# A change to a kernel

A Trainium2 kernel in Tile. Each change is traced through the code before it is run; then its result is given, and at the end why.

## The inputs

From the reference program:

~~~python
D_MODEL = 1024
BATCH = 1
SEQ = 256
DEPTH = 1
D_MIX = D_MODEL
D_LRU = D_MIX // 2
D_ATTN = D_MIX - D_LRU
N_LRU_BLOCKS = 8
LRU_BLOCK = D_LRU // N_LRU_BLOCKS
CONV_WIDTH = 4
LRU_C = 8.0
N_HEADS = 8
HEAD_DIM = D_ATTN // N_HEADS
MOBA_BLOCK = 256
MOBA_TOPK = 3
Q_CHUNK = 32
REL_BUCKETS = 32
REL_MAX_DIST = 128
N_GROUPS = 4
EXPERTS_PER_GROUP = 8
N_EXPERTS = N_GROUPS * EXPERTS_PER_GROUP
EXPERT_TOPK = 2
D_EXPERT = 256
MOE_ROWS = 128
LN_EPS = 1e-5
DEEPNORM_ALPHA = (2.0 * DEPTH) ** 0.25
DEEPNORM_BETA = (8.0 * DEPTH) ** -0.25
N_MOD = 6
D_IN_PROJ = 2 * D_LRU + 3 * D_ATTN
kernel_name = 'hymba_rglru_moba_hmoe_deepnorm_layer'
~~~

The reference program's inputs, by name, type and shape:

~~~text
x: float32 [1, 256, 1024]
c: float32 [1, 1024]
w_ada: float32 [1, 1024, 6144]
b_ada: float32 [1, 6144]
w_in: float32 [1, 1024, 2560]
conv_w: float32 [1, 4, 512]
conv_b: float32 [1, 512]
w_gate_a: float32 [1, 8, 64, 64]
b_gate_a: float32 [1, 8, 64]
w_gate_x: float32 [1, 8, 64, 64]
b_gate_x: float32 [1, 8, 64]
lru_lambda: float32 [1, 512]
rel_bias: float32 [32, 8]
norm_lru_g: float32 [1, 512]
norm_attn_g: float32 [1, 512]
w_out: float32 [1, 1024, 1024]
ln1_g: float32 [1, 1024]
ln1_b: float32 [1, 1024]
w_router_group: float32 [1, 1024, 4]
b_router_group: float32 [1, 4]
w_router_expert: float32 [1, 1024, 32]
b_router_expert: float32 [1, 32]
w1: float32 [1, 32, 1024, 256]
w3: float32 [1, 32, 1024, 256]
w2: float32 [1, 32, 256, 1024]
ln2_g: float32 [1, 1024]
ln2_b: float32 [1, 1024]
~~~

## The kernel

This version passes the check below. Parts that the changes do not touch are left out, as marked.

~~~python
import math
from contextlib import ExitStack
import numpy as np
import concourse.bass as bass
import concourse.tile as tile
from concourse import mybir
from concourse._compat import with_exitstack
F32 = mybir.dt.float32
F32R = mybir.dt.float32r
BF = mybir.dt.bfloat16
I32 = mybir.dt.int32
U32 = mybir.dt.uint32
AF = mybir.ActivationFunctionType
OP = mybir.AluOpType
AX = mybir.AxisListType
PSUM = bass.MemoryType.PSUM
DRAM = bass.MemoryType.DRAM
S, D = 256, 1024
H, DH = 8, 64
NE, DE = 32, 256
KD = D // 128
EPS = 1e-5
ALPHA = 2.0 ** 0.25
LRU_C = 8.0
# ... lines 25 to 27 left out
NS, RS = 4, 9
# ... lines 29 to 37 left out
        self.cols, self.at, self.n = [], {}, 0
# ... lines 39 to 42 left out
        self.at[name] = (self.n, a.shape[1])
# ... lines 44 to 57 left out
def shape_constants(k):
# ... lines 59 to 70 left out
    k.put("flim", np.tile([FO[c] + FW[c] * FN[c] for c in range(3)], (128, 1)))
    at = [(c, FO[c] + FW[c] * j) for c in range(3) for j in range(FN[c])]
# ... lines 73 to 75 left out
    k.put("feid", t)
    k.put("fcls", m.reshape(128, -1))
    k.put("fiota", np.tile(512 * (p // 32 + 1) + p % 32, (128, 1)))
def pack_inputs(i):
    a = Pack()
    a.put("c", i["c"].reshape(128, KD))
    a.put("ident", np.eye(128))
    a.put("bcol", i["b_ada"].reshape(48, 128).T)
    p = np.arange(128)
    a.put("iota", np.tile(p, (128, 1)))
    a.put("slot", p[:, None] + 128 * (np.arange(NU) - UA)[None, :])
# ... lines 87 to 94 left out
    a.put("lcol", np.concatenate([i["ln1_g"].reshape(128, KD), i["ln1_b"].reshape(128, KD)], 1))
# ... lines 96 to 111 left out
    rb = np.concatenate([i["rel_bias"], np.full((1, H), NEG, np.float32)], 0)
    rb = np.ascontiguousarray(np.concatenate([buckets(), rb], 1).astype(np.float32))
    return a, b, wg, rb, np.ascontiguousarray(ln)
PAR = {"cw": 0, "cb": 16, "ba": 20, "bx": 24, "lam": 28, "gl": 32, "ga": 36}
# ... lines 116 to 123 left out
def layer(ctx: ExitStack, tc: tile.TileContext, at_a, at_b, x, w_ada, b_ada, w_in, w_out, w1, w3, w2,
          pack_a, pack_b, w_gate, rb, ln, out, dbg=None):
    nc = tc.nc
    te, ve, se, ge, sy = nc.tensor, nc.vector, nc.scalar, nc.gpsimd, nc.sync
    dbg = dbg or {}
    def dump(name, ap):
        if name in dbg:
            sy.dma_start(dbg[name], ap)
    cst = ctx.enter_context(tc.tile_pool(name="cst", bufs=1))
    drm = ctx.enter_context(tc.tile_pool(name="drm", bufs=1, space=DRAM))
    ctx.enter_context(tc.manual_schedule())
    psc = ctx.enter_context(ExitStack())
    psa = psc.enter_context(tc.tile_pool(name="psa", bufs=1, space=PSUM, reuse_waits="tile"))
    psp = psc.enter_context(tc.tile_pool(name="psp", bufs=3, space=PSUM, reuse_waits="tile"))
    psx_ = ctx.enter_context(ExitStack())
    psx = psx_.enter_context(tc.tile_pool(name="psx", bufs=4, space=PSUM, side="right", reuse_waits="tile"))
    chain = ctx.enter_context(ExitStack())
    tmp = chain.enter_context(tc.tile_pool(name="tmp", bufs=2, side="right", reuse_waits="tile"))
    ch = chain.enter_context(tc.tile_pool(name="ch", bufs=1, side="right", reuse_waits="tile"))
    rowp = ctx.enter_context(tc.tile_pool(name="rowp", bufs=1, reuse_waits="tile"))
    xa = rowp.tile([128, 2048], F32, name="xa")
    xb_ = rowp.tile([128, 2048], F32, name="xb")
    mox = ctx.enter_context(tc.tile_pool(name="mox", bufs=1))
    front = ctx.enter_context(ExitStack())
    misc = front.enter_context(tc.tile_pool(name="mis", bufs=1, reuse_waits="tile")).tile([128, 4096], F32, name="misc")
    early = ctx.enter_context(ExitStack())
    split_pool = early.enter_context(tc.tile_pool(name="spl", bufs=1, reuse_waits="tile"))
    ul = split_pool.tile([128, 2, KD, 256], F32R, name="ul")
    arena = cst.tile([128, 24576], F32, name="arena")
    X = arena[:, 20480:24576]
    def slot(i):
        return arena[:, i * 4096:(i + 1) * 4096]
    def t4(i):
        return X[:, i * 1024:(i + 1) * 1024].rearrange("p (a b) -> p a b", a=4)
    turn = [0]
    def bank(pool=None):
        turn[0] += 1
        return (pool or (psx, psp)[turn[0] % 2]).tile([128, 512], F32, name="b")
    def abank():
        return psa.tile([128, 512], F32, name="a")
    xt = ch.tile([128, 2, D], F32, name="xt")
# ... lines 165 to 168 left out
    def A(name):
        o, w = at_a[name]
        return pka[:, o:o + w]
    def K(name, rows=128):
        o, w = at_b[name]
        return pkb[:rows, o:o + w]
    def P(name, m, n=1):
        o = at_a["par"][0] + PAR[name] + m
        return pka[:, o:o + n]
    ada = w_ada[0].rearrange("(p k) n -> p k n", k=KD)
    win = w_in[0].rearrange("(k p) n -> p k n", p=128)
    wov = w_out[0].rearrange("(k p) n -> p k n", p=128)
    def load(s, src):
        n, w = src.shape[1:]
        t = (slot(s) if isinstance(s, int) else s).rearrange("p (k n) -> p k n", k=n)
        for h in range(2):
            q = slice(h * n // 2, (h + 1) * n // 2)
            sy.dma_start(t[:, q], src[:, q])
        return t
    def load_vec(v, q, s):
        return load(s, ada[:, 4 * q:4 * q + 4, v * D:(v + 1) * D])
    def load_ada(g, q, s):
        return load(s, ada[:, 2 * q:2 * q + 2, g * 2048:(g + 1) * 2048])
    def load_win(j, s):
        return load(s, win[:, :, j * 512:(j + 1) * 512])
    def load_wo(j, s):
        return load(s, wov[:, 4 * j:4 * j + 4])
    se.dma_start(pka, pack_a)
    rbt = misc[:NB + 1, 3072:3464]
    sy.dma_start(xt[:, 0], x[0, 0:128])
    se.dma_start(rbt, rb)
# ... lines 200 to 208 stand in the diff
    negh = cst.tile([128, 2], F32, name="negh")
    ve.memset(negh, -0.5)
    ones32 = ch.tile([128, 32], F32, name="ones32")
    ve.memset(ones32, 1.0)
    avg = ch.tile([128, 1], F32, name="avg")
    ve.memset(avg, 1.0 / (32 * 512))
    inv32 = ch.tile([128, 1], F32, name="inv32")
    ve.memset(inv32, 1.0 / 32)
    onesf = ch.tile([128, 128], F32, name="onesf")
    ge.memset(onesf, 1.0)
    oneb = ch.tile([128, 128], BF, name="oneb")
    ge.memset(oneb, 1.0)
# ... lines 221 to 235 stand in the diff
    ve.tensor_mul(sil, sil, A("c"))
    cd = ch.tile([128, KD, 32], F32, name="cd")
    ve.tensor_copy(cd, sil[:, :, None].to_broadcast([128, KD, 32]))
    sel4 = ident[:, 0:128:32]
    pv = bank(psp)
    te.matmul(pv[:H, :384], rbt[:, 384:392], rbt[:, 0:384], start=True, stop=True)
# ... lines 242 to 287 stand in the diff
            for j in range(4):
                te.matmul(pa[32 * j:32 * j + 32, 0:256], cd[:, k], V1[v, k // 4][:, k % 4, j * 256:(j + 1) * 256],
# ... lines 290 to 302 stand in the diff
    def ahead(n):
        while len(split) < min(n, len(units)):
            w, k, scale = units[len(split)]
            t = split_pool.tile([128, 2, 512], F32R, name="w", bufs=4)
            if scale is None:
                se.activation(t[:, 0], w[:, k], AF.Copy)
                ve.tensor_sub(t[:, 1], w[:, k], t[:, 0])
            else:
                se.activation(t[:, 0], w[:, k], AF.Copy, scale=scale[:, k:k + 1])
                ve.scalar_tensor_tensor(t[:, 1], w[:, k], scale[:, k:k + 1], t[:, 0], op0=OP.mult, op1=OP.subtract)
            split.append(t)
# ... lines 314 to 325 stand in the diff
            if after:
# ... lines 327 to 333 stand in the diff
    p = vec_cols(0)
    ahead(9)
    W["q"] = load_win(2, 3)
    sy.dma_start(wgt, w_gate)
    ge.memset(brows[:, 0], 0.0)
    sy.dma_start(brows[0:128:32, 0], b_ada[4:8])
    AD[1, 0] = load_ada(1, 0, 1)
    ve.tensor_add(mod1[:, 0], p, A("bcol")[:, 0:8])
    shd = misc[:, 3072:3328].rearrange("p (k n) -> p k n", k=KD)
    ve.tensor_copy(shd, mod1[:, 0, :, None].to_broadcast([128, KD, 32]))
    def u_part(k):
        se.activation(ul[:, 0, k], nT[:, k], AF.Identity, scale=mod1[:, 1, k:k + 1], bias=mod1[:, 0, k:k + 1])
        (ge if k % 2 else ve).tensor_scalar(nT[:, k], nT[:, k], mod1[:, 1, k:k + 1], mod1[:, 0, k:k + 1], op0=OP.mult,
                                            op1=OP.add)
        ve.tensor_sub(ul[:, 1, k], nT[:, k], ul[:, 0, k])
    u_part(0)
    u_part(1)
    pb = bank(psx)
    for k in range(KD):
        j = k % 4
        te.matmul(pb[32 * j:32 * j + 32], shd[:, k], W["x"][:, k], start=(k < 4), stop=(k >= 4), skip_group_check=True,
                  tile_position=(0, 32 * j))
    W["k"] = load_win(3, 2)
    sy.dma_start(T, bass.AP(tensor=vrd.tensor, offset=vrd.offset, ap=[[1, 128], [384, H], [1, 256]]))
# ... lines 358 to 361 left out
    def shift(m):
        se.activation(xl[:, m], half(px, m), AF.Identity, bias=xb[:, m:m + 1])
    def conv(m):
        se.activation(xc[:, m], xl[:, m], AF.Identity, scale=P("cw", 12 + m), bias=P("cb", m))
        for j in range(1, 4):
            ve.scalar_tensor_tensor(xc[:, m, j:], xl[:, m, :S - j], P("cw", (3 - j) * 4 + m), xc[:, m, j:],
                                    op0=OP.mult, op1=OP.add)
    def after_y(k):
# ... lines 370 to 373 left out
        elif k == 2:
            pb2 = bank(psp)
# ... lines 376 to 378 left out
        elif k < 7 and k > 2:
# ... lines 380 to 382 left out
    rows_of(W["q"])
    py = proj_T(8, psx, after_y)
    W["v"] = load_win(4, 0)
    gy = nx[:, 1].rearrange("p (m t) -> p m t", m=4)
# ... lines 387 to 389 left out
    ge.tensor_copy(trib, K("before"))
    prior = misc[:, 1792:1857]
    over = misc[:NE, 3456:3520].rearrange("p (a b) -> p a b", a=2)
    def compare_priors():
        row, col = prior[:, :NE], prior[:NE, 2 * NE:]
        ve.tensor_add(row, A("prow")[:, :NE], A("prow")[:, NE:])
        ve.tensor_add(col, A("pcol")[:NE, 0:1], A("pcol")[:NE, 1:2])
        ve.tensor_scalar(over[:, 0], row[:NE], col, None, op0=OP.is_lt)
        ve.scalar_tensor_tensor(over[:, 1], row[:NE], col, K("before")[:NE, :NE], op0=OP.is_equal, op1=OP.mult)
        ve.tensor_add(over[:, 0], over[:, 0], over[:, 1])
    def rank_priors():
        p = bank(psx)
        te.matmul(p[:, :NE], onesf[:NE], over[:, 0], start=True, stop=True)
        ve.tensor_copy(prior[:, NE:2 * NE], p[:, :NE])
    def early_experts():
        row, rank = prior[:, :NE], prior[:, NE:2 * NE]
        ve.tensor_scalar(stat, rank, RS - 0.5, 32.0, op0=OP.is_gt, op1=OP.mult)
        ve.scalar_tensor_tensor(stat, rank, RS + NS - 0.5, stat, op0=OP.is_lt, op1=OP.mult)
        ve.tensor_scalar(e32, rank, 32.0, -32.0 * RS - 128.0 * UA, op0=OP.mult, op1=OP.add)
        ve.tensor_scalar(row, rank, 0.5, 64.0, op0=OP.is_lt, op1=OP.mult)
        ve.tensor_add(cap, stat, row)
        ve.tensor_scalar(row, rank, 1.5, 64.0, op0=OP.is_lt, op1=OP.mult)
        ve.tensor_add(cap, cap, row)
        ve.scalar_tensor_tensor(row, rank, float(NS + 1), row, op0=OP.add, op1=OP.mult)
        ve.tensor_scalar(v512, rank, 2.0, 2.0 * (1 - RS), op0=OP.mult, op1=OP.add)
        ve.tensor_mul(v512, v512, stat)
        ve.tensor_add(v512, v512, row)
        ve.tensor_scalar(v512, v512, 8.0, None, op0=OP.mult)
        ve.tensor_scalar(sel[:, 3], cap, -1.0, None, op0=OP.mult)
        ve.tensor_copy(dat[:, :, 0], K("foff"))
        eid = ch.tile([128, NS + 2], F32, name="eids")
        for j in range(NS + 2):
            ve.scalar_tensor_tensor(row, rank, float(RS + j if j < NS else j - NS), K("e"), op0=OP.is_equal, op1=OP.mult,
                                    accum_out=eid[:, j:j + 1])
        ve.tensor_scalar(eos, eid, 128.0, None, op0=OP.mult)
# ... lines 425 to 430 left out
    eos = ch.tile([128, NS + 2], I32, name="eos")
    dat = ch.tile([128, 3, NE + 1], F32, name="dat")
    def ada_mm(g, q, pt):
        for k in range(2):
            for j in range(4):
                te.matmul(pt[32 * j:32 * j + 32], cd[:, 2 * q + k], AD[g, q][:, k, j * 512:(j + 1) * 512],
                          start=(q == 0 and k == 0), stop=(q == 3 and k == 1), skip_group_check=True, tile_position=(0, 32 * j))
# ... lines 438 to 441 left out
    def vec_mm(v, q, pt):
        o = (v - 4) * 256
        for k in range(4):
            for j in range(4):
                te.matmul(pt[32 * j:32 * j + 32, o:o + 256], cd[:, 4 * q + k], V1[v, q][:, k, j * 256:(j + 1) * 256],
                          start=(q + k == 0), stop=(v == 4 and q == 1 and k == 3), skip_group_check=True,
                          tile_position=(0, 32 * j))
    def vec_rows(v, pt):
        o = (v - 4) * 256
        r = misc[:, 1536:1792] if v == 4 else tmp.tile([128, 256], F32, name="row", bufs=1)
# ... lines 452 to 458 left out
    def after_q(k):
        if k == 0:
            conv(3)
        elif k == 1:
            compare_priors()
        elif k == 3:
            pg = [[], []]
            for m in range(4):
                for g in range(2):
                    if m % 2 == 0:
                        pg[g].append(bank(psx))
                    te.matmul(half(pg[g], m), wg[:, m, g], xc[:, m], start=True, stop=True)
            for m in range(4):
                se.activation(tha[:, m], half(pg[0], m), AF.Tanh, scale=0.5, bias=hb[:, m:m + 1])
                se.activation(thx[:, m], half(pg[1], m), AF.Tanh, scale=0.5, bias=hb[:, 4 + m:5 + m])
        elif k == 5:
            exps(0)
            exps(1)
        elif k == 6:
# ... lines 478 to 480 left out
        elif k == 7:
            rank_priors()
    def exps(m):
        se.activation(av[:, m], tha[:, m], AF.Exp, scale=cs[:, 0, m:m + 1], bias=cs[:, 0, m:m + 1])
    def tanhs(m):
        se.activation(tv[:, m], tha[:, m], AF.Tanh, scale=cs[:, 1, m:m + 1], bias=cs[:, 1, m:m + 1])
    def after_k(k):
# ... lines 488 to 490 left out
        elif k == 1:
            tanhs(1)
            tanhs(2)
        elif k == 2:
            tanhs(3)
            ve.scalar_tensor_tensor(a2, a2, 1.0, tv, op0=OP.add, op1=OP.mult)
        elif k == 3:
            se.activation(a2, a2, AF.Sqrt, scale=0.25)
        elif k == 4:
            ve.tensor_mul(thx, thx, a2)
        elif k == 5:
            for m in range(4):
                ve.tensor_tensor_scan(hs[:, m], av[:, m], thx[:, m], 0.0, op0=OP.mult, op1=OP.add)
        elif k == 7:
            ve.tensor_mul(hs, hs, gy)
    def mod2_out(rows, i):
        t = drm.tile(list(rows.shape), F32, name=f"mod2d{i}")
        sy.dma_start(t, rows)
        return t
    def mod2_in(t, i):
        sy.dma_start(mod2p[:, i], t.rearrange("a n -> (a n)").rearrange("(p k) -> p k", k=KD))
# ... lines 512 to 520 left out
    se.activation(qh[0], pq[0], AF.Copy, scale=DH ** -0.5)
    ve.tensor_scalar(qh[1], pq[1], DH ** -0.5, None, op0=OP.mult)
    ada_mm(1, 1, pa1)
    V1[4, 0] = load_vec(4, 0, 4)
# ... lines 525 to 533 left out
    V1[4, 1] = load_vec(4, 1, 3)
# ... lines 535 to 544 left out
    def scores_mm(i, b, pools=(None, None)):
        n, w = (2, 256) if i else (4, 128)
        for o in range(2):
            SC[i, b + o] = bank(pools[o])
        for c in range(n):
            for o in range(2):
                h = heads(i, b + o)[c]
                m, r = h // 2, (h % 2) * 64
                te.matmul(SC[i, b + o].rearrange("p (a b) -> p a b", a=n)[:, c], qT[r:r + 64, m, i * 128:(i + 1) * 128],
                          kT[r:r + 64, m, 256 - w:256], start=True, stop=True, tile_position=(r, 0))
    def scores(i, b):
# ... lines 556 to 558 left out
        s = tmp.tile([128, 512], F32, name="s")
        z = tmp.tile([128, 12], F32, name="z")
# ... lines 561 to 563 left out
        ve.tensor_reduce(z[:, 0:n], s3, axis=AX.X, op=OP.max, negate=True)
        for c in range(n):
            se.activation(s3[:, c], s3[:, c], AF.Exp, bias=z[:, c:c + 1], accum_out=z[:, 4 + c:5 + c])
    turns = [0]
    def norm(i, b):
        s3, z = AT[i, b]
        n, w = s3.shape[1:]
        ve.reciprocal(z[:, 8:8 + n], z[:, 4:4 + n])
        at = turns[0] % 2 * 512
# ... lines 573 to 576 left out
    def pt(i, b):
        sn, at = AT[i, b]
        n, w = sn.shape[1:]
        p = bank()
# ... lines 581 to 587 left out
    def pv_mm(i, g):
        n = 2 if i else 4
        p = bank()
        for c in range(n):
            for j in range(4 // n):
                for s in range(2):
                    h = heads(i, 2 * g + s)[c]
                    te.matmul(p[s * 64:s * 64 + 64, c * 128:c * 128 + 128], V[:, j, h * 64:(h + 1) * 64],
                              AT[i, 2 * g + s][:, (j * n + c) * 128:(j * n + c) * 128 + 128], start=(j == 0),
                              stop=(j == 4 // n - 1), skip_group_check=True, tile_position=(0, 64 * s))
        m0, o = 2 * g, i * 128
        q = p[:, 0:n * 128].rearrange("p (m t) -> p m t", m=n)
        se.activation(sqa[:, m0:m0 + n, o:o + 128], q, AF.Square)
        for m in range(n):
            se.activation(mT[:, 4 + m0 + m, o:o + 128], q[:, m], AF.Copy, scale=P("ga", m0 + m))
    V = xb_[:, 0:1024].rearrange("p (i d) -> p i d", i=2)
    sqa = t4(3)
    pvv = [bank(psp) for _ in range(2)]
    def v_part(k):
        ahead(32 + k + 4)
        t = split[32 + k]
        for i in range(2):
            for wa, ua in parts3:
                te.matmul(pvv[i], ul[:, ua, k, i * 128:(i + 1) * 128], t[:, wa], start=(k + wa + ua == 0),
                          stop=(k == KD - 1 and wa == 1))
    def rms_rows(sq, pool=None):
        w = sq.shape[2]
        p = bank(pool)
        for m in range(4):
            te.matmul(p[32 * m:32 * m + 32, :w], ones32, sq[:, m], start=True, stop=True, skip_group_check=True,
                      tile_position=(0, 32 * m))
        row = tmp.tile([128, 256], F32, name="row", bufs=1)[:, :w]
        se.activation(row, p[:, :w], AF.Copy)
        return row
    def rms_cols(row, r, pool=None):
        n = r.shape[1]
        p2 = bank(pool)
        for i in range(n):
            te.matmul(p2[:, i:i + 1], row[:, i * 128:(i + 1) * 128], avg, start=True, stop=True)
        rstd_of(r, p2[:, :n])
    def wo_mm(i, h, part, pool=None):
        p = bank(pool)
# ... lines 630 to 634 left out
    def base(i, h):
        p = wo_mm(i, h, 0)
        sl = slice(h * 512, (h + 1) * 512)
        t = tmp.tile([128, 512], F32, name="s")
        ve.scalar_tensor_tensor(t, p, rl[:, i:i + 1], g1b[:, sl], op0=OP.mult, op1=OP.mult)
        ve.scalar_tensor_tensor(xt[:, i, sl], xt[:, i, sl], ALPHA, t, op0=OP.mult, op1=OP.add)
    g1b = xb_[:, 1024:2048]
    for h in range(2):
        ge.partition_broadcast(g1b[:, h * 512:(h + 1) * 512], rows1[32 * h:32 * h + 1])
    rl = ch.tile([128, 2], F32, name="rl")
    ra = ch.tile([128, 2], F32, name="ra")
# ... lines 646 to 648 left out
    scores_mm(0, 0, (psx, psx))
# ... lines 650 to 652 left out
    row = rms_rows(sqt, psx)
    ahead(40)
# ... lines 655 to 657 left out
    V1[5, 0] = load_vec(5, 0, 0)
    rms_cols(row, rl, psx)
    for k in range(5, KD):
# ... lines 661 to 664 left out
    late = ctx.enter_context(tc.tile_pool(name="lat", bufs=1, reuse_waits="tile"))
    last = late.tile([128, 4096], F32, name="last")
    V1[5, 1] = load_vec(5, 1, last)
    merge = ctx.enter_context(ExitStack())
    merge_pool = merge.enter_context(tc.tile_pool(name="mrg", bufs=1, reuse_waits="tile"))
    mT = merge_pool.tile([128, 8, 256], F32, name="mT")
    lnb = merge_pool.tile([128, 2, D], F32, name="lnb")
    for m in range(4):
        ve.tensor_scalar(mT[:, m], hs[:, m], P("gl", m), None, op0=OP.mult)
    sy.dma_start(lnb.rearrange("p i d -> p (i d)"), bass.AP(tensor=ln.tensor, offset=ln.offset, ap=[[0, 128], [1, 2 * D]]))
    pa2 = abank()
    ex = {"w1": w1[0].rearrange("e (p k) f -> (e p) (k f)", k=KD), "w3": w3[0].rearrange("e (p k) f -> (e p) (k f)", k=KD),
          "w2": w2[0].rearrange("e (p k) f -> (e p) (k f)", k=2)}
    srows = []
    def load_static(e, part):
# ... lines 680 to 682 left out
        src = ex[("w1", "w3", "w2")[part]][bass.ds(srows[e], 128)]
        sy.dma_start(place[e][1] if part == 2 else place[e][0][:, part * 2048:(part + 1) * 2048], src)
    w2_at = [arena[:, o:o + 2048] for o in (8192, 10240, 4096, 6144, 20480, 22528)]
    place = [(slot(4), w2_at[0]), (slot(3), w2_at[1]), (slot(0), w2_at[2]), (last, w2_at[3]), (misc, w2_at[4])]
# ... lines 687 to 689 left out
    wr = K("wr").rearrange("p (k e) -> p k e", k=KD)
    wsh = t4(1).rearrange("p a b -> p (a b)")[:, 0:KD * 108].rearrange("p (k e) -> p k e", k=KD)
    x2, n2 = xt, nx
# ... lines 693 to 696 left out
    ve.tensor_scalar(aid, ident, ALPHA, None, op0=OP.mult)
    def bn(i, src):
        st = tmp.tile([128, 2, 6], F32, name="bst")
        mv = tmp.tile([128, 2], F32, name="bmv", bufs=4)
        for h in range(2):
            ve.bn_stats(st[:, h], src[:, h * 512:(h + 1) * 512])
        return st, mv
    def bn_end(st, mv):
        rs = tmp.tile([128, 1], F32, name="brs", bufs=4)
        ve.bn_aggr(mv, st)
        rstd_of(rs, mv[:, 1:2])
        return mv, rs
    def z_start():
        return tmp.tile([128, 2, 6], F32, name="bst"), tmp.tile([128, 2], F32, name="bmv", bufs=4)
    def z_half(i, h, b, st, mv):
        sl = slice(h * 512, (h + 1) * 512)
        t = tmp.tile([128, 512], F32, name="s")
        ve.scalar_tensor_tensor(t, b, ra[:, i:i + 1], g1b[:, sl], op0=OP.mult, op1=OP.mult)
        ve.tensor_add(xt[:, i, sl], xt[:, i, sl], t)
        ve.bn_stats(st[:, h], xt[:, i, sl])
    def x2_of(i, mv, rs):
        for h in range(2):
            sl = slice(h * 512, (h + 1) * 512)
            ve.scalar_tensor_tensor(n2[:, i, sl], xt[:, i, sl], mv[:, 0:1], lnb[:, 0, sl], op0=OP.subtract, op1=OP.mult)
# ... lines 721 to 730 stand in the diff
        return zT
    def raw_mm(i, zT):
        p = bank(psp)
        for k in range(KD):
            te.matmul(p[:, 0:36], zT[:, k], wsh[:, k, 0:36], start=(k == 0), stop=(k == KD - 1))
        return p
    def raw_end(i, p, st):
        mv, rs = st
        t = tmp.tile([128, 36], F32, name="lgr")
        ve.scalar_tensor_tensor(t, crow[:, 0:36], mv[:, 0:1], p[:, :36], op0=OP.mult, op1=OP.add)
        ve.scalar_tensor_tensor(t, t, rs, crow[:, 72:108], op0=OP.mult, op1=OP.add)
        return t
    def logits(i, t, st):
        mv, rs = st
        ve.scalar_tensor_tensor(t, crow[:, 36:72], mv[:, 0:1], t, op0=OP.mult, op1=OP.add)
        ve.scalar_tensor_tensor(lg[:, i, 0:36], t, rs, crow[:, 108:144], op0=OP.mult, op1=OP.add)
    def cols_of(v):
        return v[:, :, None].to_broadcast([128, KD, 36])
    wsd = ch.tile([128, KD, 36], F32, name="wsd")
    wsum = ch.tile([128, 144], F32, name="wsum")
    def constants():
        ve.tensor_tensor(wsh[:, :, 36:72], wr, cols_of(mod2p[:, 1]), op=OP.mult)
        ve.tensor_tensor(wsh[:, :, 0:36], wsh[:, :, 36:72], cols_of(A("lcol")[:, 0:8]), op=OP.mult)
        ve.tensor_tensor(wsh[:, :, 72:108], wsh[:, :, 36:72], cols_of(A("lcol")[:, 8:16]), op=OP.mult)
        ve.tensor_reduce(wsum[:, 0:108], wsh.rearrange("p k e -> p e k"), axis=AX.X, op=OP.add)
    def constants_mm():
        p = bank(psp)
        te.matmul(p[:, 0:108], onesf, wsum[:, 0:108], start=True, stop=True)
        se.activation(crow[:, 0:72], p[:, 0:72], AF.Copy, scale=-1.0)
        se.activation(crow[:, 72:108], p[:, 72:108], AF.Copy)
    def constants_shift():
        ve.tensor_tensor(wsd, wr, cols_of(mod2p[:, 0]), op=OP.mult)
        ve.tensor_reduce(wsum[:, 108:144], wsd.rearrange("p k e -> p e k"), axis=AX.X, op=OP.add)
    def constants_shift_mm():
        p = bank(psp)
        te.matmul(p[:, 0:36], onesf, wsum[:, 108:144], start=True, stop=False)
        te.matmul(p[:, 0:36], onesf[0:1], K("br", 1), start=False, stop=True)
# ... lines 768 to 774 left out
    def top(i):
        ve.max(sm[:, i], lg[:, i, NE:40])
        ve.max_index(gi[:, i], sm[:, i], lg[:, i, NE:40])
        ve.tensor_scalar(mk[:, i], K("grp"), gi[:, i, 0:1], NEG, op0=OP.not_equal, op1=OP.mult)
# ... lines 779 to 781 left out
        for k in range(2):
            ve.tensor_scalar(om[:, k, i], K("e"), ei[:, i, k:k + 1], None, op0=OP.is_equal)
# ... lines 784 to 796 left out
    row = rms_rows(sqa[:, :, 0:128])
# ... lines 798 to 802 left out
    rms_cols(row, ra[:, 0:1])
# ... lines 804 to 806 left out
    scores_mm(1, 2, (psp, psp))
    scores(1, 2)
    bs = [wo_mm(0, h, 1, psx) for h in range(2)]
# ... lines 810 to 819 left out
    pv_mm(1, 0)
    vec_mm(5, 1, pa2)
    for j in range(4):
        te.matmul(pa2[32 * j:32 * j + 32, 256:512], ident[:, 32 * j:32 * j + 1].to_broadcast([128, 32]), brows[:, 1, 256:512],
                  start=False, stop=True, skip_group_check=True, tile_position=(0, 32 * j))
    row3 = cd.rearrange("p k n -> p (k n)")
    se.activation(row3, pa2[:, 256:512], AF.Copy)
    statics((3, 0), (3, 1))
    pt(1, 2)
    norm(1, 3)
    base(1, 0)
    zT0 = raw_T(0)
    x2_of(0, *lnst[0])
    pt(1, 3)
    st0 = bn_end(*bn(0, x2[:, 0]))
    constants_shift_mm()
# ... lines 836 to 849 stand in the diff
        se.activation(n2[:, i].rearrange("p (k q) -> p k q", k=KD), x2[:, i].rearrange("p (q k) -> p k q", k=KD),
                      AF.Identity, scale=rs, bias=nmr[:, i:i + 1])
    norms(0, *st0)
    sl4 = mox.tile([128, 3, 2, 2], F32, name="sl4")
    s2 = ch.tile([128, 2, NE], F32, name="s2")
    omv = ch.tile([128, 2, 2, NE], F32, name="omv")
    ohs = wsd.rearrange("p k e -> p (k e)")[:, 0:256].rearrange("p (i t) -> p i t", i=2)
    def early_slots(i, ranks):
        ve.tensor_add(s2[:, i], ranks, v512)
        ve.tensor_mul(omv[:, :, i], om[:, :, i], s2[:, i:i + 1].to_broadcast([128, 2, NE]))
        ve.tensor_reduce(sl4[:, 0, :, i], omv[:, :, i], axis=AX.X, op=OP.add)
        ve.tensor_scalar(ohs[:, i], K("fiota"), sl4[:, 0, 0, i:i + 1], None, op0=OP.is_equal)
        ve.scalar_tensor_tensor(ohs[:, i], K("fiota"), sl4[:, 0, 1, i:i + 1], ohs[:, i], op0=OP.is_equal, op1=OP.add)
    def early_rows(i):
        for k in range(KD):
            te.matmul(pgs[k // 4][:, k % 4 * 128:k % 4 * 128 + 128], n2[:, i, k * 128:(k + 1) * 128], ohs[:, i],
                      start=(i + k % 4 == 0), stop=(i == 1), skip_group_check=True)
    te.matmul(pl0[:, 64:96], trib, mb[:, 0], start=True, stop=True)
    bs.append(wo_mm(1, 1, 1, psx))
    zs = z_start()
    z_half(1, 0, bs[0], *zs)
    early_slots(0, pl0[:, 64:96])
    pgs = [bank(psp) for _ in range(2)]
    early_rows(0)
    statics((2, 2), (3, 2))
    z_half(1, 1, bs[1], *zs)
    lnst.append(bn_end(*zs))
    nhl = []
    def high_part(i):
        nhl.append(rowp.tile([128, 2, D], F32R, name=("xa", "xb")[i]))
        se.activation(nhl[i][:, 0], n2[:, i], AF.Copy)
# ... lines 881 to 892 stand in the diff
    for j in range(4):
        te.matmul(acc[1][j // 2][:, j % 2 * 256:j % 2 * 256 + 256], ident[:, 32 * j:32 * j + 1].to_broadcast([128, 128]), row3,
                  start=True, stop=True)
    acc_init(0, 1)
    for h in range(2):
        se.activation(g2b[:, h * 512:(h + 1) * 512], acc[1][h], AF.Copy)
    x2_of(1, *lnst[1])
    st1 = bn(1, x2[:, 1])
    st1 = bn_end(*st1)
    t1 = raw_end(1, pl1, lnst[1])
    norms(1, *st1)
    merge.close()
    fifth = ctx.enter_context(tc.tile_pool(name="fif", bufs=1, reuse_waits="tile")).tile([128, 4096], F32, name="fifth")
    place.append((fifth, w2_at[5]))
    statics((4, 2), (5, 0), (5, 1), (5, 2))
# ... lines 908 to 914 left out
    p = bank(psp)
# ... lines 916 to 924 left out
    gw = mox.tile([128, 2, 2], F32, name="gw")
    gt = ch.tile([128, 2, 8], F32, name="gt")
    ns = ch.tile([128, NE], F32, name="ns")
    gr = ch.tile([128, 4 * NE + 3], F32, name="gr")
    inc = ch.tile([128, 3, NE + 1], F32, name="inc")
    g4 = gr[:, 0:4 * NE].rearrange("p (c e) -> p c e", c=4)
    def c3(name):
        return K(name).rearrange("p (c e) -> p c e", c=3)
    cls = ch.tile([128, 3, NE], F32, name="cls")
    jnk = ch.tile([128, 3, NE], F32, name="jnk")
    eid = ch.tile([128, 2], F32, name="eid")
    eof = mox.tile([128, 2], I32, name="eof")
    eng_sp = mybir.EngineType.SP
    at_of = {}
    def bring(c, ks, to):
        for k in ks:
            if (c, k) not in at_of:
                r = sum(FN[:c]) + k
                at_of[c, k] = nc.values_load(eof[r:r + 1, 0:1], engines=[eng_sp], min_val=0, max_val=(NE - 1) * 128)
        return [(at_of[c, k], q) for k, q in zip(ks, to)]
    def bring_all(l, halves=False):
        for part, name in enumerate(("w1", "w3")):
            for row, q in l:
                sy.dma_start(place[q][0][:, part * 2048:(part + 1) * 2048], ex[name][bass.ds(row, 128)])
        for cols in (slice(0, 512), slice(512, 1024)) if halves else (slice(0, 1024),):
            for row, q in l:
                sy.dma_start(place[q][1].rearrange("p (j n) -> p j n", j=2)[:, :, cols],
                             ex["w2"][bass.ds(row, 128)].rearrange("p (j n) -> p j n", j=2)[:, :, cols])
    early_slots(1, rk[:, 1])
    ve.tensor_sub(ns, n_all, cap)
    ve.tensor_tensor(g4, ns[:, None, :].to_broadcast([128, 4, NE]), K("fthr").rearrange("p (c e) -> p c e", c=4), op=OP.is_gt)
    ve.tensor_sub(cls, g4[:, 0:3], g4[:, 1:4])
# ... lines 957 to 968 stand in the diff
    se.activation(gs[:, 2], gs[:, 2], AF.Exp)
    warm = ch.tile([128, 1], F32, name="warm")
    se.activation(warm, ones32[:, 0:1], AF.Silu)
    kept_d = drm.tile([128, 9 * NE], F32, name="keptd")
    se.dma_start(kept_d, keepers.rearrange("p c e -> p (c e)"))
    early_rows(1)
    xs0 = x2[:, 0].rearrange("p (k t) -> p k t", k=KD)
    for k in range(KD):
        q, sc, sh = pgs[k // 4][:, k % 4 * 128:k % 4 * 128 + 128], mod2p[:, 1, k:k + 1], mod2p[:, 0, k:k + 1]
        if k > 3:
# ... lines 979 to 984 stand in the diff
                for o, w, q in groups:
                    te.matmul(ph[o:o + w, a * 256:(a + 1) * 256], xs[:, k, o:o + w],
                              place[q][0].rearrange("p (a k f) -> p a k f", a=2, k=KD)[:, a, k], start=(k == 0),
                              stop=(k == KD - 1), skip_group_check=True, tile_position=(0, o))
    first = [(32 * g, 32, g) for g in range(4)]
    ph0 = abank()
    products(ph0, first, xs0)
    ge4 = ch.tile([128, 2, NE], F32, name="ge4")
    ve.tensor_mul(sel[:, 0:3], cls, inc[:, :, 0:NE])
    ve.tensor_reduce(ns, sel.rearrange("p c e -> p e c"), axis=AX.X, op=OP.add)
    ve.tensor_tensor(ge4, rkc[:, 0:2], cap[:, None, :].to_broadcast([128, 2, NE]), op=OP.is_ge)
    ve.tensor_tensor(s2, rkc[:, 0:2], ns[:, None, :].to_broadcast([128, 2, NE]), op=OP.add)
    ve.tensor_mul(s2, s2, ge4)
    ve.tensor_mul(omv, om, s2[:, None].to_broadcast([128, 2, 2, NE]))
    ve.tensor_reduce(sl4[:, 1], omv, axis=AX.X, op=OP.add)
    slf = mox.tile([128, NF, 4], F32, name="slf")
    ve.tensor_tensor(sl4[:, 2], sl4[:, 0], sl4[:, 1], op=OP.max)
    ve.tensor_sub(slf, sl4[:, 2].rearrange("p a b -> p (a b)")[:, None, :].to_broadcast([128, NF, 4]),
                  A("fbase")[:, :, None].to_broadcast([128, NF, 4]))
    ve.scalar_tensor_tensor(gs[:, 3], gs[:, 2], 1.0, gs[:, 1], op0=OP.add, op1=OP.mult)
    ve.reciprocal(gw[:, 0], gs[:, 3])
# ... lines 1006 to 1009 left out
    mo = ctx.enter_context(tc.tile_pool(name="mo", bufs=1, side="right", reuse_waits="tile"))
    xg = [mo.tile([128, KD, 256], F32, name="xg0")]
    psc.close()
    pms = [ctx.enter_context(tc.tile_pool(name=f"pm{b}", bufs=1, space=PSUM, reuse_waits="tile")) for b in range(4)]
# ... lines 1014 to 1016 left out
    xg.append(mo.tile([128, KD, 256], F32, name="xg1"))
    oh = mox.tile([128, 2, 256], F32R, name="oh")
# ... lines 1019 to 1034 left out
    def gather(sls, x):
        n = 128 * len(sls)
        for i in range(2):
            for c, sl in enumerate(sls):
                for h, part in enumerate(sl if isinstance(sl, tuple) else (sl,)):
                    cols = slice(64 * h, 64 * h + 64) if isinstance(sl, tuple) else slice(0, 128)
                    o, row = oh[:, i, c * 128:(c + 1) * 128][:, cols], A("iota")[:, cols]
                    ve.tensor_scalar(o, row, part[:, i:i + 1], None, op0=OP.is_equal)
                    ve.scalar_tensor_tensor(o, row, part[:, 2 + i:3 + i], o, op0=OP.is_equal, op1=OP.add)
        def run():
            for b in range(4):
# ... lines 1046 to 1051 left out
                for k in (2 * b, 2 * b + 1):
                    q = p[:, (k % 2) * 256:(k % 2) * 256 + n]
                    sc, sh = mod2p[:, 1, k:k + 1], mod2p[:, 0, k:k + 1]
                    if b % 2:
                        se.activation(xg[x][:, k, :n], q, AF.Identity, scale=sc, bias=sh)
# ... lines 1057 to 1062 left out
    yh = mo.tile([128, D], F32R, name="yh")
    yl = mo.tile([128, D], F32R, name="yl")
    hh = mo.tile([128, 256], F32, name="hh")
    hT = mo.tile([128, 2, 128], F32, name="hT")
    def combine(h):
        sl = slice(h * 512, (h + 1) * 512)
        for y in (yh, yl):
            for i in range(2):
                te.matmul(acc[i][h], G[:, i * 128:(i + 1) * 128], y[:, sl], start=False, stop=False, skip_group_check=True)
    def unit(groups, col, x=0, c=0, then=None, ph=None, end=False):
        before = ph is None
        ws = mo.tile([128, 1], F32, name="ws", bufs=2)
        def weights():
            junk = mo.tile([128, 512], F32, name="ys", bufs=2)
            ve.scalar_tensor_tensor(junk, srow, col, wrow, op0=OP.is_equal, op1=OP.mult, accum_out=ws)
# ... lines 1078 to 1102 left out
        ps = [mbank() for _ in range(2)]
        for j, h in ((0, 0), (0, 1), (1, 0), (1, 1)) if len(groups) == 4 and not end else ((0, 0), (1, 0), (0, 1), (1, 1)):
            for o, w, q in groups:
                te.matmul(ps[h][o:o + w], hT[:, j, o:o + w], place[q][1][:, j * 1024 + h * 512:j * 1024 + (h + 1) * 512],
                          start=(j == 0), stop=(j == 1), skip_group_check=True, tile_position=(0, o))
        low = []
        for h, p in enumerate(ps):
            ys = mo.tile([128, 512], F32, name="ys", bufs=2)
# ... lines 1111 to 1115 left out
            for o in range(0, 512, q):
                sl = slice(h * 512 + o, h * 512 + o + q)
# ... lines 1118 to 1122 left out
    tmp = mo
    lnb2 = xg[1].rearrange("p k t -> p (k t)").rearrange("p (i d) -> p i d", i=2)
    lnr = mo.tile([128, 512], F32, name="lnr")
    ge.memset(lnr, 0.0)
    for i in range(2):
        ge.dma_start(lnr[64 * i:64 * i + 33:32], ln[2 + i:3 + i].rearrange("a (h n) -> (a h) n", h=2))
    def ln2_rows():
        for j in range(4):
            ge.partition_broadcast(lnb2[:, j // 2, j % 2 * 512:j % 2 * 512 + 512], lnr[32 * j:32 * j + 1])
    st = mo.tile([128, 2, 2, 6], F32, name="st")
    def last_rows():
        for h in range(2):
            if rows_end:
                y = rows_end.pop(0)
                for i in range(2):
                    te.matmul(acc[i][h], Gs[:, i * 128:(i + 1) * 128], y, start=False, stop=False, skip_group_check=True)
            else:
                combine(h)
            for i in range(2):
                ve.bn_stats(st[:, i, h], acc[i][h])
    def finish():
        ot = arena[:, 2 * D:4 * D].rearrange("p (i d) -> p i d", i=2)
        cols = [slice(h * 512, (h + 1) * 512) for h in range(2)]
        pe = [mbank() for _ in range(2)]
        for h in range(2):
            te.matmul(pe[h], ident[:, 64 + 32 * h:65 + 32 * h].to_broadcast([128, 128]), lnr, start=True, stop=False)
        mv = mo.tile([128, 2, 2], F32, name="mvs")
        rs = mo.tile([128, 2], F32, name="rss")
        for i in range(2):
            ve.bn_aggr(mv[:, i], st[:, i])
        rstd_of(rs, mv[:, :, 1])
        dg = hh[:, 0:128]
        se.activation(dg, ident, AF.Copy, scale=rs[:, 1:2])
        def center(i, h):
            ve.scalar_tensor_tensor(ot[:, i, cols[h]], acc[i][h], mv[:, i, 0:1], lnb2[:, 0, cols[h]], op0=OP.subtract, op1=OP.mult)
        def scale(i, h):
            ve.scalar_tensor_tensor(ot[:, i, cols[h]], ot[:, i, cols[h]], rs[:, i:i + 1], lnb2[:, 1, cols[h]], op0=OP.mult, op1=OP.add)
        def store(i, h):
            sy.dma_start(out[0, i * 128:(i + 1) * 128, cols[h]], ot[:, i, cols[h]])
# ... lines 1162 to 1200 left out
    def long():
# ... lines 1202 to 1210 left out
        def K(name):
            o, w = at_b[name]
            return pkb[:, o:o + w]
# ... lines 1214 to 1221 left out
        blk, inc = [take(3 * NE).rearrange("p (a e) -> p a e", a=3) for _ in range(2)]
# ... lines 1223 to 1225 left out
        jnk = take(NE)
# ... lines 1227 to 1240 left out
        ve.tensor_scalar(r, ns, 192.0, None, op0=OP.is_gt)
# ... lines 1242 to 1253 left out
        ve.scalar_tensor_tensor(r[:, 0:8], K("e")[:, 0:8], 4.0, n32_.to_broadcast([128, 8]), op0=OP.mult, op1=OP.is_lt,
                                accum_out=un[:, 0:1])
# ... lines 1256 to 1271 left out
        ve.scalar_tensor_tensor(base_b, q1, 2.0, q2, op0=OP.mult, op1=OP.add)
        ve.tensor_tensor(cm, rk[:, None].to_broadcast([128, 2, 2, NE]), both(ts), op=OP.is_lt)
        ve.scalar_tensor_tensor(base_b, base_b, 32.0, thr, op0=OP.mult, op1=OP.subtract)
# ... lines 1275 to 1281 left out
        ve.tensor_reduce(sl4, omv, axis=AX.X, op=OP.add)
# ... lines 1283 to 1285 left out
        def unit(u, ng, at, x, c, then=None):
# ... lines 1287 to 1293 left out
        def fetch(a, ks, at, what="132", sync=False, have=False):
            n = sync_n if sync else pool_n
            def one(k, to, name):
                if sync:
                    row = nc.values_load(eoi[a][0:1, k:k + 1], engines=[mybir.EngineType.SP], min_val=0, max_val=(NE - 1) * 128)
# ... lines 1299 to 1346 left out
        def first_of_c(at, what="132", sync=True):
# ... lines 1348 to 1425 left out
~~~

## The check

Each version is built for the chip and then run in the instruction-level simulator with its race detector on. The run must end, and the outputs must be finite and agree with the reference within bounds. A version can fail by a data race, a semaphore race, a deadlock, NaN or inf, wrong values, a read of memory that it has not written, or a refusal by the build. The simulator fills memory that was never written with NaN and refuses most reads of bytes that still belong to an earlier tile. Tile gives a tile its slot at its first write; tiles of one tag take their slots in the order in which the code first writes them, while other ready work may be reordered; a deadlock over slots is found when the kernel is built.

## Change 1, to the kernel above

~~~diff
--- before.py
+++ after.py
@@ -200,9 +200,10 @@
     sy.dma_start(xt[:, 1], x[0, 128:256])
     AD, W = {}, {}
     V1 = {}
-    V1[1, 0] = load_vec(1, 0, 0)
-    V1[1, 1] = load_vec(1, 1, 1)
-    W["x"] = load_win(0, 2)
+    W["x"] = slot(2).rearrange("p (k n) -> p k n", k=KD)
+    for a in range(2):
+        V1[1, a] = load(a, ada[:, :, D + a * 512:D + a * 512 + 512])
+        sy.dma_start(W["x"][:, 4 * a:4 * a + 4], win[:, 4 * a:4 * a + 4, 0:512])
     V1[0, 0] = load_vec(0, 0, 3)
     V1[0, 1] = load_vec(0, 1, 4)
     ident = A("ident")
@@ -221,15 +222,6 @@
     def rstd_of(dst, var):
         ve.tensor_scalar(dst, var, EPS, None, op0=OP.add)
         ge.tensor_tensor(dst, dst, negh[:, :dst.shape[1]], op=OP.pow)
-    def stats(src):
-        st = tmp.tile([128, 2, 6], F32, name="bst")
-        mv = tmp.tile([128, 2], F32, name="bmv", bufs=4)
-        rs = tmp.tile([128, 1], F32, name="brs", bufs=4)
-        for h in range(2):
-            ve.bn_stats(st[:, h], src[h] if isinstance(src, (list, tuple)) else src[:, h * 512:(h + 1) * 512])
-        ve.bn_aggr(mv, st)
-        rstd_of(rs, mv[:, 1:2])
-        return mv, rs
     sil = ch.tile([128, KD], F32, name="sil")
     se.activation(sil, A("c"), AF.Tanh, scale=0.5)
     ve.tensor_scalar(sil, sil, 0.5, 0.5, op0=OP.mult, op1=OP.add)
@@ -242,46 +234,77 @@
     vr = misc[:H, 2048:2432]
     nx = ch.tile([128, 2, D], F32, name="nx")
     nxT = [bank(psx) for _ in range(4)]
-    for i in range(2):
-        mv, rs = stats(xt[:, i])
-        ve.tensor_scalar(nx[:, i], xt[:, i], mv[:, 0:1], rs, op0=OP.subtract, op1=OP.mult)
+    lnx = [(tmp.tile([128, 2, 6], F32, name="bst"), tmp.tile([128, 2], F32, name="bmv", bufs=4),
+            tmp.tile([128, 1], F32, name="brs", bufs=4)) for _ in range(2)]
+    def x_stats(i, h):
+        ve.bn_stats(lnx[i][0][:, h], xt[:, i, h * 512:(h + 1) * 512])
+    def x_scale(i):
+        ve.bn_aggr(lnx[i][1], lnx[i][0])
+        rstd_of(lnx[i][2], lnx[i][1][:, 1:2])
+    def x_norm(i):
+        ve.tensor_scalar(nx[:, i], xt[:, i], lnx[i][1][:, 0:1], lnx[i][2], op0=OP.subtract, op1=OP.mult)
         for k in range(KD):
             te.transpose(nxT[k // 2][:, (k % 2) * 256 + i * 128:(k % 2) * 256 + i * 128 + 128],
                          nx[:, i, k * 128:(k + 1) * 128], ident)
+    x_stats(0, 0)
+    x_stats(0, 1)
+    x_scale(0)
+    x_stats(1, 0)
+    x_norm(0)
+    x_stats(1, 1)
+    x_scale(1)
+    x_norm(1)
     nT = X[:, 2048:4096].rearrange("p (k t) -> p k t", k=KD)
-    for b in range(4):
+    def n_parts(b):
         q = slice(2 * b, 2 * b + 2)
         n = nxT[b].rearrange("p (k t) -> p k t", k=2)
         se.activation(ul[:, 0, q], n, AF.Copy)
-        ve.tensor_copy(nT[:, q], n)
         ve.tensor_sub(ul[:, 1, q], n, ul[:, 0, q])
-    ve.tensor_copy(vr, pv[:H, :384])
+    def n_copy(b):
+        ve.tensor_copy(nT[:, 2 * b:2 * b + 2], nxT[b].rearrange("p (k t) -> p k t", k=2))
     vrd = drm.tile([H, 384], F32, name="vrd")
-    se.dma_start(vrd, vr)
     T = xa.rearrange("p (h j) -> p h j", h=H)
     hb = ch.tile([128, 8], F32, name="hb")
-    ge.tensor_scalar(hb, P("ba", 0, 8), 0.5, None, op0=OP.mult)
     sp = ch.tile([128, 6, 4], F32, name="sp")
-    lam = P("lam", 0, 4)
-    a_, w_, s_, q_, acc_, r_ = [sp[:, i] for i in range(6)]
-    ve.tensor_scalar(a_, lam, -1.0, None, op0=OP.mult)
-    ve.tensor_tensor(a_, a_, lam, op=OP.max)
-    se.activation(w_, a_, AF.Exp, scale=-1.0)
-    ge.tensor_scalar(s_, w_, 2.0, None, op0=OP.add)
-    ve.reciprocal(s_, s_)
-    ge.tensor_mul(s_, s_, w_)
-    ge.tensor_mul(q_, s_, s_)
-    ge.memset(acc_, 1.0 / 19)
-    for n in range(8, -1, -1):
-        ge.tensor_mul(acc_, acc_, q_)
-        ge.tensor_scalar(acc_, acc_, 1.0 / (2 * n + 1), None, op0=OP.add)
-    ge.tensor_mul(acc_, acc_, s_)
-    ve.tensor_scalar(r_, lam, -1.0, 0.0, op0=OP.mult, op1=OP.max)
-    ge.tensor_scalar(acc_, acc_, 2.0, None, op0=OP.mult)
-    ge.tensor_add(r_, r_, acc_)
     cs = ch.tile([128, 2, 4], F32, name="cs")
-    ge.tensor_scalar(cs[:, 0], r_, -0.5 * LRU_C, None, op0=OP.mult)
-    ge.tensor_scalar(cs[:, 1], r_, 0.5 * LRU_C, None, op0=OP.mult)
+    def bias_rows():
+        ve.tensor_copy(vr, pv[:H, :384])
+        se.dma_start(vrd, vr)
+    def gate_constants():
+        ge.tensor_scalar(hb, P("ba", 0, 8), 0.5, None, op0=OP.mult)
+        lam = P("lam", 0, 4)
+        a_, w_, s_, q_, acc_, r_ = [sp[:, i] for i in range(6)]
+        ve.tensor_scalar(a_, lam, -1.0, None, op0=OP.mult)
+        ve.tensor_tensor(a_, a_, lam, op=OP.max)
+        se.activation(w_, a_, AF.Exp, scale=-1.0)
+        ge.tensor_scalar(s_, w_, 2.0, None, op0=OP.add)
+        ve.reciprocal(s_, s_)
+        ge.tensor_mul(s_, s_, w_)
+        ge.tensor_mul(q_, s_, s_)
+        ge.memset(acc_, 1.0 / 19)
+        for n in range(8, -1, -1):
+            ge.tensor_mul(acc_, acc_, q_)
+            ge.tensor_scalar(acc_, acc_, 1.0 / (2 * n + 1), None, op0=OP.add)
+        ge.tensor_mul(acc_, acc_, s_)
+        ve.tensor_scalar(r_, lam, -1.0, 0.0, op0=OP.mult, op1=OP.max)
+        ge.tensor_scalar(acc_, acc_, 2.0, None, op0=OP.mult)
+        ge.tensor_add(r_, r_, acc_)
+        ge.tensor_scalar(cs[:, 0], r_, -0.5 * LRU_C, None, op0=OP.mult)
+        ge.tensor_scalar(cs[:, 1], r_, 0.5 * LRU_C, None, op0=OP.mult)
+    def scale_mm(a):
+        pa = abank()
+        for k in range(KD):
+            for j in range(4):
+                te.matmul(pa[32 * j:32 * j + 32, 0:128], cd[:, k], V1[1, a][:, k, j * 128:(j + 1) * 128], start=(k == 0),
+                          stop=(k == KD - 1), skip_group_check=True, tile_position=(0, 32 * j))
+        r = tmp.tile([128, 256], F32, name="row", bufs=1)[:, 0:128]
+        ve.tensor_copy(r, pa[:, 0:128])
+        return r
+    def scale_end(a, r):
+        p = bank(psp)
+        te.matmul(p[:, 0:4], r, sel4, start=True, stop=True)
+        q = slice(4 * a, 4 * a + 4)
+        ve.scalar_tensor_tensor(mod1[:, 1, q], p[:, 0:4], 1.0, A("bcol")[:, 8 + 4 * a:12 + 4 * a], op0=OP.add, op1=OP.add)
     def vec_cols(v):
         pa = abank()
         for k in range(KD):
@@ -290,13 +313,17 @@
                           start=(k == 0), stop=(k == KD - 1), skip_group_check=True, tile_position=(0, 32 * j))
         r = tmp.tile([128, 256], F32, name="row", bufs=1)
         ve.tensor_copy(r, pa[:, 0:256])
-        p = bank(psp if v else psx)
+        p = bank(psx)
         for s in range(2):
             te.matmul(p[:, s:8:2], r[:, s * 128:(s + 1) * 128], sel4, start=True, stop=True)
         return p[:, 0:8]
     mod1 = ch.tile([128, 2, 8], F32, name="mod1")
-    p = vec_cols(1)
-    ve.scalar_tensor_tensor(mod1[:, 1], p, 1.0, A("bcol")[:, 8:16], op0=OP.add, op1=OP.add)
+    n_parts(0)
+    r = scale_mm(0)
+    n_parts(1)
+    scale_end(0, r)
+    n_parts(2)
+    n_parts(3)
     units, split = [], []
     def rows_of(w, scale=None):
         units.extend((w, k, scale) for k in range(KD))
@@ -314,12 +341,14 @@
     def half(bs, m):
         return bs[m // 2][:, (m % 2) * 256:(m % 2) * 256 + 256]
     parts3 = ((0, 0), (0, 1), (1, 0))
-    def proj_T(u, pool, after=None):
+    def proj_T(u, pool, after=None, mid=None, most=None):
         bs = [bank(pool) for _ in range(2)]
         for k in range(KD):
-            ahead(u + k + 4)
+            ahead(most(k) if most else u + k + 4)
             t = split[u + k]
             for m in range(4):
+                if mid and m == 2:
+                    mid(k)
                 for a, b in parts3:
                     te.matmul(half(bs, m), t[:, a, m * 128:(m + 1) * 128], ul[:, b, k], start=(k + m % 2 + a + b == 0),
                               stop=(k == KD - 1 and a == 1), skip_group_check=True)
@@ -327,7 +356,20 @@
                 after(k)
         return bs
     rows_of(W["x"], mod1[:, 1])
-    px = proj_T(0, psp)
+    row = [None]
+    def after_x(k):
+        if k < 4:
+            n_copy(k)
+        if k == 2:
+            row[0] = scale_mm(1)
+        elif k == 5:
+            bias_rows()
+        elif k == 6:
+            gate_constants()
+    def mid_x(k):
+        if k == 3:
+            scale_end(1, row[0])
+    px = proj_T(0, psp, after_x, mid_x, lambda k: 4 if k < 4 else 8)
     W["y"] = load_win(1, 0)
     sy.dma_start(pkb, pack_b)
     rows_of(W["y"])
@@ -721,10 +763,10 @@
         for h in range(2):
             sl = slice(h * 512, (h + 1) * 512)
             ve.scalar_tensor_tensor(xt[:, i, sl], n2[:, i, sl], rs, lnb[:, 1, sl], op0=OP.mult, op1=OP.add)
-    def raw_T(i):
+    def raw_T(i, pool=None):
         zT = t4(3 * i).rearrange("p a b -> p (a b)").rearrange("p (k t) -> p k t", k=KD)
         for b in range(2):
-            p = bank(psp)
+            p = bank(pool or psp)
             for k in range(4):
                 te.transpose(p[:, k * 128:(k + 1) * 128], xt[:, i, 4 * b + k::KD], ident)
             se.activation(zT[:, 4 * b:4 * b + 4], p.rearrange("p (a t) -> p a t", a=4), AF.Copy)
@@ -836,14 +878,14 @@
     pv_mm(1, 1)
     pl0 = raw_mm(0, zT0)
     constants_mm()
+    row = rms_rows(sqa[:, :, 128:256], psp)
     t0 = raw_end(0, pl0, lnst[0])
     logits(0, t0, st0)
     top(0)
     base(1, 1)
     statics((4, 0), (4, 1), (0, 2), (1, 2))
-    row = rms_rows(sqa[:, :, 128:256], psp)
+    rms_cols(row, ra[:, 1:2], psp)
     bs = [wo_mm(1, 0, 1, psx)]
-    rms_cols(row, ra[:, 1:2], psp)
     nmr = ch.tile([128, 2], F32, name="nmr")
     def norms(i, mv, rs):
         ge.tensor_scalar(nmr[:, i:i + 1], mv[:, 0:1], rs, -1.0, op0=OP.mult, op1=OP.mult)
@@ -881,12 +923,12 @@
     def low_part(i, eng):
         eng.tensor_sub(nhl[i][:, 1], n2[:, i], nhl[i][:, 0])
     high_part(0)
+    zT1 = raw_T(1, psx)
     psx_.close()
     accp = ctx.enter_context(tc.tile_pool(name="accp", bufs=1, space=PSUM, side="right", reuse_waits="tile"))
     acc = [[accp.tile([128, 512], F32, name=f"acc{i}{h}") for h in range(2)] for i in range(2)]
     def acc_init(i, h):
         te.matmul(acc[i][h], aid, x2[:, i, h * 512:(h + 1) * 512], start=True, stop=False, skip_group_check=True)
-    zT1 = raw_T(1)
     acc_init(0, 0)
     pl1 = raw_mm(1, zT1)
     g2b = mox.tile([128, D], F32, name="g2b")
@@ -957,12 +999,6 @@
     ve.tensor_mul(dat[:, :, 1:], cls, c3("fmul"))
     ve.tensor_tensor_scan(inc.rearrange("p c e -> p (c e)"), K("fseg"), dat.rearrange("p c e -> p (c e)"), 0.0,
                           op0=OP.mult, op1=OP.add)
-    ve.scalar_tensor_tensor(jnk, inc[:, :, 1:], K("feid"), c3("fcls"), op0=OP.is_le, op1=OP.mult, accum_out=eid[:, 0:1])
-    ve.tensor_scalar(eof[:, 0:1], eid[:, 0:1], NE - 1.0, 128.0, op0=OP.min, op1=OP.mult)
-    flag = mox.tile([128, 1], I32, name="flag")
-    ve.tensor_tensor(gr[:, 4 * NE:], inc[:, :, NE], K("flim"), op=OP.is_gt)
-    ve.tensor_reduce(eid[:, 1:2], gr[:, 3 * NE:], axis=AX.X, op=OP.add)
-    ve.tensor_copy(flag, eid[:, 1:2])
     se.activation(rkc, p[:, 0:96].rearrange("p (i e) -> p i e", i=3), AF.Copy)
     for i in range(2):
         se.activation(gt[:, i], lg[:, i, NE:40], AF.Exp, bias=gs[:, 0, i:i + 1], accum_out=gs[:, 1, i:i + 1])
@@ -979,6 +1015,12 @@
             se.activation(xs0[:, k], q, AF.Identity, scale=sc, bias=sh)
         else:
             ve.tensor_scalar(xs0[:, k], q, sc, sh, op0=OP.mult, op1=OP.add)
+    ve.scalar_tensor_tensor(jnk, inc[:, :, 1:], K("feid"), c3("fcls"), op0=OP.is_le, op1=OP.mult, accum_out=eid[:, 0:1])
+    ve.tensor_scalar(eof[:, 0:1], eid[:, 0:1], NE - 1.0, 128.0, op0=OP.min, op1=OP.mult)
+    flag = mox.tile([128, 1], I32, name="flag")
+    ve.tensor_tensor(gr[:, 4 * NE:], inc[:, :, NE], K("flim"), op=OP.is_gt)
+    ve.tensor_reduce(eid[:, 1:2], gr[:, 3 * NE:], axis=AX.X, op=OP.add)
+    ve.tensor_copy(flag, eid[:, 1:2])
     def products(ph, groups, xs):
         for a in range(2):
             for k in range(KD):
~~~

### Trace

1. Inventory, in diff order.
 - Loads: `V1[1, a]` becomes an eight-k, 512-column view in slots 0 and 1. `W["x"]` is filled by two DMAs in slot 2.
 - `stats` is removed. `lnx` holds tags `bst`, `bmv`, `brs`, with `x_stats`, `x_scale`, `x_norm`.
 - The PSUM readout splits into `n_parts` and `n_copy`. The copy of `pv` moves into `bias_rows`, and the gate constants into `gate_constants`.
 - New `scale_mm`/`scale_end` use `abank()`, tag `row` and `bank(psp)`. `vec_cols` now takes `bank(psx)`.
 - `proj_T` gains `mid` and `most`; `after_x` and `mid_x` are hooked in.
 - `raw_T` gains a pool. `rms_rows`/`rms_cols` for rows 128:256 move. `raw_T(1, psx)` precedes `psx_.close()`.
 - The `jnk`/`eid`/`eof`/`flag` block moves below the `xs0` loop.

2. Load shapes. `ada[:, :, D + a * 512:D + a * 512 + 512]` is [128, 8, 512], 4096 words, which fills one slot. `load` cuts k into 0:4 and 4:8. For `W["x"]`, a=0 fills k 0..3 and a=1 fills k 4..7 of `win[..., 0:512]`, the same bytes as `load_win(0, 2)`. All eight k are written before `ahead` reads them.

3. Is the scale still the same vector? `scale_mm(a)` puts index a*512 + j*128 + t at row 32j, column t. `sel4` picks rows 0, 32, 64, 96, so p[t, j] is index (4a+j)*128 + t, stored in `mod1[:, 1, 4a+j]`. The old form put column 2j+s at index (2j+s)*128 + t, which is the same layout. The bias columns are 8+4a to 11+4a: 8..11, then 12..15. All 128 rows of `r` are written, because `cd` repeats each value 32 times and j covers four strips. The map holds.

4. Layer norm order. Each of the two `lnx` entries has its own `bst` (bufs 2), `bmv` and `brs` (bufs 4). Both halves of `bst` are written before `bn_aggr`, and `x_scale(i)` precedes `x_norm(i)`. The four `nxT` banks fill psx; i=0 fills columns 0:128 and 256:384 of each, i=1 the others. Nothing is missing here.

5. Does `ahead` use a scale column too early? For k=0..3 `most` gives 4, so units 0..3 use columns 0..3 from `scale_end(0, r)`. At k=4 it gives 8, and units 4..7 use columns 4..7, written by `scale_end(1, ...)` inside k=3. Four `w` slots carry units 0..3, whose last reads at k=0..3 precede the reuse. That closes.

6. `row` and `abank`, one slot each. `scale_mm(0)` writes and `scale_end(0)` reads; `scale_mm(1)` comes after k=2 and its reader is in k=3; then `vec_cols(0)` follows. Each user is finished before the next starts, so one slot is enough.

7. psx occupancy. `nxT` holds four of four until `n_copy(3)` after k=3. No psx bank is first written before that, since `vec_cols(0)` runs after `proj_T`. psx closes.

8. psp occupancy, three slots of tag `b`. The name `pv` is written by `te.matmul(pv[:H, :384], ...)` before the diff's code. Its one printed reader is now `ve.tensor_copy(vr, pv[:H, :384])` in `bias_rows`, reached at `elif k == 5` of `after_x`. In program order:
 - `pv`: 1 live.
 - `scale_end(0, r)`: 2 live, back to 1 once `mod1` columns 0..3 are computed.
 - `px = proj_T(0, psp, ...)`: `bs[0]` written at k=0, m=0 and `bs[1]` at k=0, m=2, so 3 live.
 - k=3, m=2: `mid_x` calls `scale_end(1, row[0])`, whose `p = bank(psp)` needs a fourth slot.
 `px` is complete only at k=7 and is read later by `shift`, so neither of its banks can be given up. `pv` can be released only by its copy after k=5.

9. Can that copy run ahead of the blocked matmul? Its data are ready, so the question is engine order. The body runs under `ctx.enter_context(tc.manual_schedule())`, which points to the written order. On VectorE the written order is: `ve.scalar_tensor_tensor(mod1[:, 1, q], p[:, 0:4], ...)` at k=3, the subtract parts of `ahead(8)` at k=4, then `tensor_copy(vr, pv)` after k=5. With that order kept, the copy cannot pass the first of these. That first one reads the very `p` whose TensorE write waits for the slot. The `px` matmuls of k=4 and later likewise stand behind the blocked one in TensorE's written order. The cycle is: matmul into `p` waits on release of `pv`; the release waits on the copy; the copy stands behind the `mod1` operation; that operation waits on `p`. In the old code the copy of `pv` stood before `vec_cols(1)` and `proj_T`, so `px` plus one bank fitted in three.

10. Could another reader or slot relieve it? The PSUM total is 1 + 3 + 4 = 8 banks, all of the chip's eight per partition, so there is no ninth. `scale_end` names `psp` outright, so the `turn` parity plays no part. The one extra `bank` call does flip the parity of later default calls; part of those lines are left out, and the finding does not rest on them.

11. Later places, briefly. `rms_rows(..., psp)` after `constants_mm` holds `pl0`, a short-lived `constants_mm` bank and its own: three at most. `raw_T(1, psx)` reads `xt[:, 1]` after both `z_half(1, ...)` calls, and the two `bs` banks are already read by them. The moved block reads `inc`, `gr` and `cls`, all written above it; `K("feid")` and `K("flim")` are constants; its printed writes still precede the later pool closings. Moving `gate_constants` to k=6 still precedes `exps`, `tanhs` and the `hb` reads in `after_q`. `bias_rows` writes `vrd` before the DMA into `T`.

12. Weighing. The arithmetic and layouts of the split scale vector hold. The one fault is the fourth live psp tile at k=3, with `pv` held to k=5 by VectorE's own order. With the written order kept it is certain, and it would be met while the kernel is built. The remaining doubt is whether the scheduler may pull the ready copy of `pv` ahead. The forecast is a deadlock over PSUM slots.

Verdict before the run: it deadlocks (chance of passing: 17 in 100).

### Result

The version deadlocked.

~~~text
DeadlockException: Deadlock detected!
Tile b_315 (needed by I-316, InstMatmult from kernel.py::305) is waiting for a slot of tag 'b' (without tag= or offset=, a tile's tag is its name) of pool 'psp' (bufs=3); all of that tag's slots are held by b_129, b_221, b_222.
If the tiles on a line above must be live at the same time, raise bufs= for their tag or give some of them another tag.
  line 1464, in kernel: with tile.TileContext(nc) as tc:
~~~

## Trying a fix

Steps 8 and 9 found it: b_315 is the `p` of `scale_end(1, row[0])`, b_129 is `pv`, and b_221 and b_222 are the `px` banks. `bias_rows` must read `pv` before that matmul; running it after k=1 does so and stays inside `proj_T`.

~~~diff
--- before.py
+++ after.py
@@ -363,5 +363,5 @@
         if k == 2:
             row[0] = scale_mm(1)
-        elif k == 5:
+        elif k == 1:
             bias_rows()
         elif k == 6:
~~~

`pv` is copied after k=1, before the matmul at k=3, so psp holds at most the two `px` banks and one more. `pv`, `vr` and `vrd` are ready for it. The main risk is later: the extra `bank` call flips later default pool choices, partly in left-out lines, and the first deadlock could hide one there. The printed counts leave room, so a pass is likelier. Chance of passing: 80 in 100.

The patched version passed the check.

The run confirms that reading `pv` after k=1 clears the fault and that no other fault stops the check; it was not run on a chip. The patch cures the fault by order alone, with no added slot. It gives up only the late place of the `vr` copy and its DMA. By the printed order, the `k == 2` branch would also do, since `scale_end(1, row[0])` comes at k=3. The doubt about left-out default `bank` calls did not come true.

## Why change 1 failed

The deciding rule is that a tile waits at its first write for a slot of its tag, and that a deadlock over slots is found when the kernel is built; both come from the check's text. It becomes a cycle when the read that would free a slot stands, in its engine's order, behind an operation that needs the waiting tile. That the written order is kept is what `manual_schedule()` suggests and what the runs agree with. Before the change, `pv` was copied before `vec_cols(1)` and `proj_T`.

On a chip. The build stops while the instructions are being ordered, so no program exists and nothing reaches a chip.

The trace in hindsight. The forecast was right. Steps 8 and 9 decided it, and their count and cycle hold.

One loose detail is in step 8: `pv` "is written by" its matmul "before the diff's code". That line stands between the hunk that removes `stats` and the hunk that starts at `vr`; the count is unaffected. Step 7 says that `nxT` holds four banks until `n_copy(3)`, but by the printed readers bank b is done after `n_copy(b)`, so the first is free after k=0; its finding is unaffected. One false detail is in step 11: the moved block does not read `cls`. It reads `inc`, `gr`, `eid` and the constants `K("feid")`, `c3("fcls")` and `K("flim")`, and its inputs are ready all the same.

Step 9 inferred the written order from `manual_schedule()`, a partial guess. The result settles the doubt in step 12 for this copy: the build did not pull it ahead. The parity flip of step 10 did no harm in the patched version, which passed with it. The trace named no second fault, and none showed.

To carry over. When a change moves the last read of a tile later, count the live tiles of its tag at every first write of a new one that now comes before that read, and check whether the moved read stands behind an operation that needs that new tile.
